# A change to a kernel

A Trainium2 kernel in raw Bass. Each change is traced through the code before it is run; then its result is given, and at the end why.

## The inputs

From the reference program:

~~~python
D_MODEL = 1024
BATCH = 1
SEQ = 256
DEPTH = 2
GRID_W = 64
CTX_LEN = 256
N_MIXERS = 2
EPS = 1e-6
N_MOD = 6
M_HEADS = 8
M_DK = 64
M_DV = 128
M_CHUNK = 64
M_CONV = 3
M_F_BIAS = 3.5
H_HEADS = 8
H_DK = 128
H_DV = 128
H_CHUNK = 32
FFN_HIDDEN = 2816
N_EXPERTS = 8
TOP_K = 2
EXPERT_HIDDEN = 2816
F32 = jnp.float32
kernel_name = 'hybrid_mlstm_hgrn2_moe_dit'
_drawn_inputs = setup_inputs
def setup_inputs(seed: int = 0) -> dict:
    key = jax.random.key(seed)
    keys = jax.random.split(key, 24)
    D = D_MODEL
    n_even = (DEPTH + 1) // 2
    n_odd = DEPTH // 2
    m_in = 2 * M_HEADS * M_DK + 2 * M_HEADS * M_DV + 4 * M_HEADS
    h_in = 3 * H_HEADS * H_DK + 2 * H_HEADS * H_DV
    def nrm(k, shape, scale):
        return jax.random.normal(k, shape, jnp.float32) * scale
    gate_offset = jnp.tile(jnp.array([0.0, M_F_BIAS, 0.0, M_F_BIAS], jnp.float32)[:, None], (1, M_HEADS))
    return {
        'x': nrm(keys[0], (BATCH, SEQ, D), 1.0),
        'c': nrm(keys[1], (BATCH, D), 1.0),
        'ctx': nrm(keys[2], (BATCH, CTX_LEN, D), 1.0),
        'c_ctx': nrm(keys[3], (D,), 1.0),
        'mod_w': nrm(keys[4], (DEPTH, D, N_MOD * D), 0.5 * D ** -0.5),
        'mod_b': nrm(keys[5], (DEPTH, N_MOD * D), 0.02),
        'norm_g': 1.0 + nrm(keys[6], (DEPTH, 4, D), 0.1),
        'm_w_in': nrm(keys[7], (n_even, D, m_in), D ** -0.5),
        'm_b_gate': gate_offset + nrm(keys[8], (n_even, 4, M_HEADS), 0.5),
        'm_w_conv': nrm(keys[9], (n_even, M_CONV, 2 * M_HEADS * M_DK), M_CONV ** -0.5),
        'm_g_head': 1.0 + nrm(keys[10], (n_even, M_HEADS * M_DV), 0.1),
        'm_w_out': nrm(keys[11], (n_even, M_HEADS * M_DV, D), (M_HEADS * M_DV) ** -0.5),
        'h_w_in': nrm(keys[12], (n_odd, D, h_in), D ** -0.5),
        'h_b_f': nrm(keys[13], (n_odd, 2, H_HEADS * H_DK), 0.1),
        'h_lb_raw': nrm(keys[14], (n_odd, 2, H_HEADS * H_DK), 1.0),
        'h_g_head': 1.0 + nrm(keys[15], (n_odd, H_HEADS * H_DV), 0.1),
        'h_w_out': nrm(keys[16], (n_odd, H_HEADS * H_DV, D), (H_HEADS * H_DV) ** -0.5),
        'f_w_gu': nrm(keys[17], (n_even, D, 2 * FFN_HIDDEN), D ** -0.5),
        'f_w_down': nrm(keys[18], (n_even, FFN_HIDDEN, D), FFN_HIDDEN ** -0.5),
        'e_w_router': nrm(keys[19], (n_odd, D, N_EXPERTS), D ** -0.5),
        'e_b_router': nrm(keys[20], (n_odd, N_EXPERTS), 0.01),
        'e_w_gu': nrm(keys[21], (n_odd, N_EXPERTS, D, 2 * EXPERT_HIDDEN), D ** -0.5),
        'e_w_down': nrm(keys[22], (n_odd, N_EXPERTS, EXPERT_HIDDEN, D), EXPERT_HIDDEN ** -0.5),
    }
def setup_inputs(seed=0):
    import zlib
    import numpy as np
    out = dict(_drawn_inputs(seed))
    spreads = {}
    factors = {'h_b_f': 2.876, 'e_b_router': 8.0}
    for name, (base, spread) in spreads.items():
        noise = np.random.default_rng([zlib.crc32(name.encode()), seed]).standard_normal(out[name].shape)
        drawn = base * np.exp(spread * noise) if base else spread * noise
        out[name] = jnp.asarray(drawn.astype(out[name].dtype))
    for name, factor in factors.items():
        out[name] = (out[name] * factor).astype(out[name].dtype)
    return out
~~~

## The kernel

This version passes the check below. Parts that the changes do not touch are left out, as marked.

~~~python
from contextlib import ExitStack
import concourse.bass as bass
from concourse import mybir
from concourse.alu_op_type import AluOpType as ALU
F32 = mybir.dt.float32
F32R = mybir.dt.float32r
I32 = mybir.dt.int32
U8 = mybir.dt.uint8
ACT = mybir.ActivationFunctionType
AX = mybir.AxisListType
P = 128
D = 1024
KD = D // P
CTX, LAT = 256, 256
T = CTX + LAT
NT = T // P
# ... lines 17 to 20 left out
DV = 128
# ... lines 22 to 29 left out
W_PIECE = KD * P
# ... lines 31 to 34 left out
RING = 2
SLOT = KD * HALF
# ... lines 37 to 62 left out
        self.count = [0] * RING
# ... lines 64 to 123 left out
class Background:
# ... lines 125 to 127 left out
    def __init__(self, k, sem):
        self.k, self.nc = k, k.nc
        self.loaded = [sem(f"bg_loaded{i}") for i in range(BG_RING)]
        self.used, self.summed, self.taken = sem("bg_used"), sem("bg_summed"), sem("bg_taken")
        self.bias_in, self.gain_in, self.cleared = sem("bg_bias_in"), sem("bg_gain_in"), sem("bg_cleared")
        self.first_op, self.first_step, self.gains_before = [0], [0], [0]
# ... lines 134 to 149 left out
    def load(self, sp, i):
        q, c = i // KD, i % KD
        layer, m = self.MODS[q]
        if c == 0:
            if q in self.CLEARED:
                sp.wait_ge(self.cleared, self.CLEARED[q])
            if q:
                sp.wait_ge(self.used, self.ops_through((q - 1) * KD))
            sp.dma_start(self.bias_rows[q][0:1, :], self.k.a["mod_b"][layer:layer + 1, m * D:(m + 1) * D]).then_inc(self.bias_in, 16)
        if i >= BG_RING:
            sp.wait_ge(self.used, self.ops_through(i - BG_RING))
        sp.dma_start(self.slot(i), self.k.a["mod_w"][layer, c * P:(c + 1) * P, m * D:(m + 1) * D]).then_inc(self.loaded[i % BG_RING], 16)
# ... lines 162 to 166 left out
    def op(self, dve, i, n):
# ... lines 168 to 172 left out
        if c == 0:
            if n == 0:
                dve.wait_ge(self.bias_in, 16 * (q + 1))
                if q in self.ACC_BEFORE:
                    dve.wait_ge(self.summed, self.first_step[self.ACC_BEFORE[q] + 1])
# ... lines 178 to 182 left out
    def item(self, dve, i):
        for n in range(len(self.streams(i // KD))):
            self.op(dve, i, n)
    def sum(self, pe, q, n, bank, taken):
        k, streams = self.k, self.streams(q)
        pe.wait_ge(self.used, self.first_op[q + 1])
        if taken:
            pe.wait_ge(self.taken, taken)
        if self.is_gate(q):
            j, half = streams[n // 2], n % 2
            last = self.nc.tensor.matmul(k.ps[:, bank, :], k.ones[:, :], self.acc[q][j][:, half * HALF:(half + 1) * HALF],
                                         start=True, stop=True)
        else:
            for j in streams:
                for c in range(KD):
                    last = self.nc.tensor.matmul(k.ps[:, bank, 2 * c + j:2 * c + j + 1], self.acc[q][j][:, c * P:(c + 1) * P],
                                                 k.ones[:, 0:1], start=True, stop=True)
        last.then_inc(self.summed, 1)
    def take(self, dve, q, n, bank):
        k, streams = self.k, self.streams(q)
        layer, m = self.MODS[q]
        dve.wait_ge(self.summed, self.first_step[q] + n + 1)
        if self.is_gate(q):
            dve.wait_ge(self.gain_in, 16 * self.gains_before[q + 1])
            j, half = streams[n // 2], n % 2
            gate = k.gate[:, m // 3, j, half * HALF:(half + 1) * HALF]
            self.nc.vector.tensor_tensor(gate, gate, k.ps[:, bank, :], ALU.mult).then_inc(self.taken, 1)
        else:
            j0, j1 = streams[0], streams[-1] + 1
            self.nc.vector.tensor_copy(k.mod_cols[:, m, :, j0:j1],
                                       k.ps[:, bank, 0:2 * KD].rearrange("p (c j) -> p c j", j=2)[:, :, j0:j1]).then_inc(self.taken, 1)
    def scale(self, dve, q):
        layer, m = self.MODS[q]
        dve.wait_ge(self.taken, self.first_step[q + 1])
        mod_scale(self.k, layer, m // 3)
class SideVector:
    def __init__(self, k, m):
# ... lines 220 to 222 left out
        self.added, self.summed, self.taken = k.sem("side_added"), k.sem("side_summed"), k.sem("side_taken")
# ... lines 224 to 232 left out
    def load(self, sp, c):
        if c >= 2:
            sp.wait_ge(self.scaled, 2 * (c - 1))
        sp.dma_start(self.slots[c % 2], self.k.a["mod_w"][0, c * P:(c + 1) * P, self.m * D:(self.m + 1) * D]).then_inc(self.loaded[c % 2], 16)
    def multiply(self, act, n):
# ... lines 238 to 242 left out
        self.nc.scalar.activation(self.product, self.slots[c % 2], ACT.Copy, scale=self.k.c_cols[:, c, j:j + 1]).then_inc(self.scaled, 1)
# ... lines 244 to 252 left out
    def sum(self, pe, bank):
        pe.wait_ge(self.added, 2 * KD)
        for j in range(2):
            for c in range(KD):
                last = self.nc.tensor.matmul(self.k.ps[:, bank, 2 * c + j:2 * c + j + 1], self.acc(j)[:, c * P:(c + 1) * P],
                                             self.k.ones[:, 0:1], start=True, stop=True)
        last.then_inc(self.summed, 1)
    def take(self, dve, bank):
        dve.wait_ge(self.summed, 1)
        self.nc.vector.tensor_copy(self.k.mod_cols[:, self.m, :, :],
                                   self.k.ps[:, bank, 0:2 * KD].rearrange("p (c j) -> p c j", j=2)).then_inc(self.taken, 1)
# ... lines 264 to 269 left out
def opening(k):
# ... lines 271 to 283 left out
    with nc.Block() as block:
        @block.sync
        def _(sp):
            def unit(n):
# ... lines 288 to 323 left out
        def _(act):
# ... lines 325 to 352 left out
            nc.scalar.activation(k.rms[:, 0:NT], k.ssq[:, 0:NT], ACT.Sqrt, bias=k.eps[:, 0:1], scale=1.0 / D).then_inc(root, 1)
# ... lines 354 to 363 left out
        def _(pe):
# ... lines 365 to 371 left out
            def turn_row(n):
                pe.wait_ge(row_copied, n + 1)
                for c in range(4):
                    at = (4 * n + c) * 2
# ... lines 376 to 448 left out
def norm_in(k, name, which, tiles, column_major=False, u_cols=None):
    u_cols = k.u_cols if u_cols is None else u_cols
# ... lines 451 to 453 left out
    t0, t1 = tiles[0], tiles[-1] + 1
# ... lines 455 to 462 left out
    with nc.Block() as block:
        @block.scalar
        def _(act):
# ... lines 466 to 468 left out
            act.wait_ge(squared, len(tiles))
            nc.scalar.activation(k.rms[:, t0:t1], k.ssq[:, t0:t1], ACT.Sqrt, bias=k.eps[:, 0:1],
                                 scale=1.0 / D).then_inc(root, 1)
            for c in range(1, KD, 2):
                act.wait_ge(turned, c + 1)
                for j in streams:
                    src, dst = views(c, j)
                    nc.scalar.activation(dst, src, ACT.Identity, bias=k.mod_cols[:, 3 * which, c, j:j + 1],
                                         scale=k.mod_scale[:, which, c, j:j + 1])
        @block.vector
        def _(dve):
            dve.wait_ge(root, 1)
            nc.vector.reciprocal(k.rstd[:, t0:t1], k.rms[:, t0:t1]).then_inc(recip, 1)
# ... lines 482 to 499 left out
def residual_scalar(k, act, r, tiles, copies, summed=None):
    nc = k.nc
    if copies:
        for n, i in enumerate(tiles):
            act.wait_ge(r.ready, r.ready_value(i, 0))
            nc.scalar.activation(k.tok[:, i, 0:HALF], k.ps[:, r.bank(i, 0), :], ACT.Copy).then_inc(r.copied_a, 1)
    for n, i in enumerate(tiles):
# ... lines 507 to 513 left out
        nc.scalar.activation(k.rms[:, i:i + 1], k.ssq[:, i:i + 1], ACT.Sqrt, bias=k.eps[:, 0:1],
                             scale=1.0 / D).then_inc(r.root, 1)
def residual_vector(k, dve, r, tiles, which, copies):
    nc = k.nc
    if copies:
        for n, i in enumerate(tiles):
            dve.wait_ge(r.ready, r.ready_value(i, 1))
            nc.vector.tensor_copy(k.tok[:, i, HALF:D], k.ps[:, r.bank(i, 1), :]).then_inc(r.copied_b, 1)
# ... lines 522 to 528 left out
def residual_sems(k, name, bank, ready_value):
    r = Names()
    r.bank, r.ready_value = bank, ready_value
# ... lines 532 to 534 left out
class TileTail:
    def __init__(self, k, name, gate, norm, banks, u, column_major, t0=0):
        self.k, self.nc, self.gate, self.norm, self.banks, self.u, self.column_major = k, k.nc, gate, norm, banks, u, column_major
# ... lines 538 to 540 left out
        self.links, self.t0 = 0, t0
# ... lines 542 to 545 left out
    def root_of_y(self, act, i, rest=None):
        k = self.k
        self.nc.scalar.activation(k.rms[:, i:i + 1], k.ssq[:, i:i + 1], ACT.Sqrt, bias=k.eps[:, 0:1] if rest is None else rest,
                                  scale=1.0 / D).then_inc(self.root, 1)
    def squares_of_resid(self, act, i):
        k = self.k
        act.wait_ge(self.added, i - self.t0 + 1)
        self.nc.scalar.activation(k.tok[:, i, :], k.resid[:, i, :], ACT.Square, accum_out=k.ssq2[:, i:i + 1]).then_inc(self.squared2, 1)
        act.wait_ge(self.squared2, i - self.t0 + 1)
        self.nc.scalar.activation(k.rms2[:, i:i + 1], k.ssq2[:, i:i + 1], ACT.Sqrt, bias=k.eps[:, 0:1], scale=1.0 / D).then_inc(self.root2, 1)
    def normalize(self, act, i):
        k = self.k
        act.wait_ge(self.recip2, i - self.t0 + 1)
        self.nc.scalar.activation(k.tok[:, i, :], k.resid[:, i, :], ACT.Copy, scale=k.rstd2[:, i:i + 1]).then_inc(self.normed, 1)
    def into_resid(self, dve, i, parts):
        k, nc = self.k, self.nc
        dve.wait_ge(self.root, i - self.t0 + 1)
# ... lines 563 to 572 left out
    def reciprocal(self, dve, i):
        k = self.k
        dve.wait_ge(self.root2, i - self.t0 + 1)
        self.nc.vector.reciprocal(k.rstd2[:, i:i + 1], k.rms2[:, i:i + 1]).then_inc(self.recip2, 1)
    def turn(self, pe, i):
        k = self.k
        pe.wait_ge(self.normed, i - self.t0 + 1)
# ... lines 580 to 589 left out
    def shifted_by_scalar(self, act, j):
        k = self.k
        act.wait_ge(self.turned, 2 * j + 2 - self.t0)
        for c in range(KD // 2, KD):
            src, dst = self.column(c, j)
            self.nc.scalar.activation(dst, src, ACT.Identity, bias=k.mod_cols[:, 3 * self.norm, c, j:j + 1],
                                      scale=k.mod_scale[:, self.norm, c, j:j + 1])
    def shifted_by_vector(self, dve, j):
        k = self.k
        dve.wait_ge(self.turned, 2 * j + 2 - self.t0)
# ... lines 600 to 603 left out
class Pieces:
    def __init__(self, k, name, u0, kinds, jobs, ready, high, low, u_raw=None, late=None):
        self.nc, self.s, self.u0, self.kinds, self.jobs, self.ready = k.nc, k.stream, u0, kinds, jobs, ready
        self.high, self.low, self.u_raw, self.late = high, low, u_raw, late or {}
# ... lines 608 to 610 left out
        self.count = 4 * len(kinds)
# ... lines 612 to 620 left out
    def parts(self, p):
        high, low = self.late[p] if p in self.late else (self.high[p % 2], self.low[p % 2])
        return self.view(high, p), self.view(low, p)
    def done(self, p):
        if self.by_rows(p) and p % 4 < 3:
            return self.rows_used, sum(self.by_rows(i) and i % 4 < 3 for i in range(p + 1))
        return self.ready, (self.jobs[p // 4][-1] if self.by_rows(p) else self.jobs[p // 4][p % 4]) + 1
    def split_high(self, act, p):
        if p >= self.count:
# ... lines 630 to 632 left out
        if p >= 2 and p not in self.late:
            act.wait_ge(*self.done(p - 2))
        self.nc.scalar.activation(self.parts(p)[0], self.raw(p), ACT.Copy).then_inc(self.high_done, 1)
    def split_low(self, dve, p):
        if p >= self.count:
# ... lines 638 to 641 left out
    def split_u_high(self, act):
        for c in range(KD):
            self.nc.scalar.activation(self.k.u_high[:, c, :], self.u_raw[:, c, :], ACT.Copy).then_inc(self.u_high_done, 1)
            if c in (1, 3):
                self.split_high(act, c // 2)
    def split_u_low(self, dve):
        for c in range(KD):
            dve.wait_ge(self.u_high_done, c + 1)
            self.nc.vector.tensor_tensor(self.k.u_low[:, c, :], self.u_raw[:, c, :], self.k.u_high[:, c, :].bitcast(F32),
# ... lines 651 to 653 left out
def mlstm_in(k):
# ... lines 655 to 659 left out
    units = 7
    jobs = [list(range(4 * u, 4 * u + 4)) for u in range(6)]
    w = Pieces(k, "m", u0 + 1, ["columns"] * 2 + ["rows"] * 2 + ["columns"] * 2, jobs, job_ready, k.m_parts_high, k.m_parts_low, k.u_raw)
# ... lines 663 to 670 stand in the diff
        def _(sp):
            bg.load_gain(sp, 0)
            for i in range(2):
                bg.load(sp, i)
            side.load(sp, 1)
            s.send(sp, u0 + 3)
            side.load_bias(sp)
            side.load(sp, 0)
            s.send(sp, u0 + 4)
            for c in (2, 3):
                side.load(sp, c)
            for r in range(5, 24):
                if r % 4 == 1:
                    s.send(sp, u0 + 4 + r // 4)
                if r in loads_at:
                    bg.load(sp, loads_at[r])
                if r in (6, 8, 10, 12):
                    side.load(sp, r // 2 + 1)
        @block.tensor
        def _(pe):
            s.arrived(pe, u0)
            w_gate = rows_of(4 * HEADS)(s.slot(u0))
            for c in range(KD):
                last = nc.tensor.matmul(k.ps[0:32, 0, :], w_gate[:, c, :], k.u_raw[:, c, :], start=(c == 0), stop=(c == KD - 1))
            last.then_inc(gates_ready, 1)
            def bank_free(r):
                if r >= 12:
                    pe.wait_ge(job_copied, r - 3)
                elif r >= 4:
# ... lines 700 to 730 left out
            for r in range(24):
                (rows_piece if w.by_rows(r) else columns_piece)(r)
                if r == 0:
                    pe.wait_ge(gates_copied, 2)
                    for g in range(2):
                        nc.tensor.matmul(k.ps[0:16, 6 + g, :], k.gate_sel[0:32, 2 * g, :], k.gates_f[0:32, :],
                                         start=True, stop=False)
# ... lines 738 to 747 stand in the diff
                    pe.wait_ge(scan_ready, 1)
                    for q, src in enumerate((k.scan_a, k.scan_a_rev, k.scan_e, k.scan_e_rev)):
                        for i in range(NT):
# ... lines 751 to 754 left out
        def _(act):
            def gates():
# ... lines 757 to 759 left out
                nc.scalar.activation(k.scan_t[0:16, :], k.scan_t[0:16, :], ACT.Exp, scale=-1.0).then_inc(act_own, 1)
                act.wait_ge(act_own, 2)
                nc.scalar.activation(k.scan_t[0:16, :], k.scan_t[0:16, :], ACT.Ln, bias=1.0).then_inc(scan_input, 1)
            def copy(r):
# ... lines 764 to 766 left out
                elif r < 16:
# ... lines 768 to 771 left out
                else:
# ... lines 773 to 775 left out
                    elif r == 20:
                        act.wait_ge(side.summed, 1)
                    nc.scalar.activation(k.o_cols[:, r - 16, :], k.ps[:, 1 + r % 4, :], ACT.Sigmoid).then_inc(job_copied, 1)
            w.split_u_high(act)
            for r in range(24):
# ... lines 781 to 783 left out
                elif r % 4 < 3:
# ... lines 785 to 793 left out
                if r == 15:
                    act.wait_ge(exp_ready, 1)
                    nc.scalar.activation(k.scan_e[0:16, :], k.scan_e[0:16, :], ACT.Exp, scale=-1.0).then_inc(act_own, 1)
# ... lines 797 to 802 left out
        def _(dve):
# ... lines 804 to 822 left out
            for r in range(8):
# ... lines 824 to 837 left out
                if r == 3:
                    scan()
                if r in items_at:
# ... lines 841 to 849 stand in the diff
            for dst, src in ((k.scan_a_rev, k.scan_a), (k.scan_m_rev, k.scan_m), (k.scan_e_rev, k.scan_e)):
                last = nc.vector.tensor_copy(dst[0:16, :].rearrange("p (s t) -> p s t", s=2),
                                             src[0:16, :].rearrange("p (s t) -> p s t", s=2)[:, :, ::-1])
# ... lines 853 to 861 stand in the diff
                nc.vector.tensor_copy(k.a_cols[:, :, 8 * d:8 * d + 8], c[:, 0, d, :, 8 * d:8 * d + 8])
                nc.vector.tensor_copy(k.e_cols[:, :, 8 * d:8 * d + 8], c[:, 1, d, :, 8 * d:8 * d + 8])
SEEN = {0: [(0, 4), (1, 4), (2, 4), (3, 4)], 1: [(0, 4), (0, 4), (2, 3), (2, 4)]}
# ... lines 865 to 871 left out
def mlstm_heads(k):
# ... lines 873 to 882 left out
    with nc.Block() as block:
        @block.tensor
        def _(pe):
            def scores(h):
# ... lines 887 to 889 left out
                for j in range(NT):
                    bank, col = score_cols(j)
                    t0 = 0 if j < 2 else 256
                    last = nc.tensor.matmul(k.ps[:, bank, col + t0:col + T], k.qk[base:base + 64, 4 + h // 2, j * P:(j + 1) * P],
                                            k.qk[base:base + 64, h // 2, t0:T], start=True, stop=True)
# ... lines 895 to 904 left out
            def values(n):
# ... lines 906 to 909 left out
                for i in range(NT):
                    js = SOURCES[d][i]
                    for m, j in enumerate(js):
# ... lines 913 to 919 left out
            for n in range(turns):
                if n % 2 == 0 and n:
                    scores(n // 2)
                    spread_m(n)
# ... lines 924 to 931 stand in the diff
            def squares_of(h):
                act.wait_ge(added, h + 1)
                if h >= 2:
                    act.wait_ge(squares, NT * (h - 1))
                for i in range(NT):
                    at = ((h % 2) * NT + i) * DV
                    nc.scalar.activation(k.junk[:, at:at + DV], k.tok[:, i, h * DV:(h + 1) * DV], ACT.Square,
                                         accum_out=k.head_sum[:, i * HEADS + h:i * HEADS + h + 1]).then_inc(squares, 1)
            nc.scalar.activation(k.m_pick[0:16, :], k.ident[0:16, 0:16], ACT.Copy).then_inc(m_split, 1)
            for d, src in enumerate((k.scan_m, k.scan_m_rev)):
                act.wait_ge(m_split, 2 * d + 1)
                nc.scalar.activation(k.m_high[0:16, d, :], src[0:16, :], ACT.Copy).then_inc(m_split, 1)
            for n in range(turns):
# ... lines 945 to 948 left out
                for j in range(NT):
                    t0, t1 = (x * P for x in SEEN[d][j])
                    if n:
                        act.wait_ge(probs, 4 * (n - 1) + j + 1)
                    nc.scalar.activation(decay[:, j, t0:t1], k.ps[:, 3 + d, t0:t1], ACT.Exp, scale=-1.0,
# ... lines 954 to 957 left out
            nc.scalar.activation(sums, sums, ACT.Sqrt, bias=k.eps[:, 0:1], scale=1.0 / DV).then_inc(rooted, 1)
        @block.vector
        def _(dve):
            chain = Chain(dve, own)
            for d, src in enumerate((k.scan_m, k.scan_m_rev)):
                dve.wait_ge(m_split, 2 * d + 2)
                nc.vector.tensor_tensor(k.m_low[0:16, d, :], src[0:16, :], k.m_high[0:16, d, :].bitcast(F32), ALU.subtract).then_inc(m_split, 1)
            def weigh(n):
# ... lines 966 to 969 left out
                for j in range(NT):
                    t0, t1 = (x * P for x in SEEN[d][j])
                    bank, col = score_cols(j)
                    dve.wait_ge(weighed, 4 * n + j + 1)
                    nc.vector.scalar_tensor_tensor(out=prob[:, n % 2, j, t0:t1], in0=k.ps[:, bank, col + t0:col + t1],
                                                   scalar=SHIFT, in1=decay[:, j, t0:t1], op0=ALU.mult,
# ... lines 976 to 987 left out
                nc.vector.tensor_tensor(part[:, d, :].rearrange("p (i c) -> p i c", i=NT), out[:, :, 0:DV],
                                        den.unsqueeze(2).to_broadcast([P, NT, DV]), ALU.mult).then_inc(summed, 1)
            for n in range(turns):
# ... lines 991 to 1000 stand in the diff
            chain.link(nc.vector.reciprocal(sums, sums))
            for i in range(NT):
                scale_heads(k, nc.vector, i, i, 0, HEADS - 1)
        @block.gpsimd
        def _(pool):
# ... lines 1006 to 1010 left out
            for n in range(turns):
                d = n % 2
                pool.wait_ge(probs, 4 * n + 4)
                flat = k.u_area[:, d * NT * T:(d + 1) * NT * T]
                diag = bass.AP(flat.tensor, flat.offset, [list(flat.ap[0]), [T + P, NT], [1, P]])
                sign = 1 if d == 0 else -1
                pool.affine_select(out=diag, in_=diag, compare_op=ALU.is_ge, fill=0.0, base=0,
                                   pattern=[[0, NT], [sign, P]], channel_multiplier=-sign).then_inc(masked, 1)
# ... lines 1019 to 1025 stand in the diff
    squared, rooted, normed = k.sem(name + "_hsq"), k.sem(name + "_hroot"), k.sem(name + "_hnormed")
# ... lines 1027 to 1033 stand in the diff
    sums_of = lambda n: k.head_sum[:, n * HEADS:(n + 1) * HEADS]
    split_behind = (0, 2, 5, 7)
    h_cols = k.big[:, 0:KD * T].rearrange("p (c t) -> p c t", c=KD)
# ... lines 1037 to 1042 stand in the diff
                sp.wait_ge(w.low_done, 4)
                load_expert_unit(k, sp, 0, 0)
                sp.wait_ge(w.low_done, 8)
                load_expert_unit(k, sp, 0, 1)
                load_expert_unit(k, sp, 0, 2)
        @block.scalar
        def _(act):
            if heads_scaled:
                h = HEADS - 1
                for i in tiles:
# ... lines 1053 to 1056 left out
                nc.scalar.activation(sums, sums, ACT.Sqrt, bias=k.eps[:, 0:1], scale=1.0 / DV).then_inc(rooted, 1)
            else:
                for n, i in enumerate(tiles):
                    nc.scalar.activation(k.sq[:, n, :], k.tok[:, i, :], ACT.Square).then_inc(squared, 1)
                for n in range(n_t):
                    act.wait_ge(own, n + 1)
                    nc.scalar.activation(sums_of(n), sums_of(n), ACT.Sqrt, bias=k.eps[:, 0:1], scale=1.0 / DV).then_inc(rooted, 1)
            for h in range(HEADS):
                act.wait_ge(cols_copied, h + 1)
                nc.scalar.activation(k.u_high[:, h, col0:col0 + width], h_cols[:, h, col0:col0 + width], ACT.Copy).then_inc(w.u_high_done, 1)
                if h in split_behind:
                    w.split_high(act, split_behind.index(h))
            for p in range(len(split_behind), w.count):
                w.split_high(act, p)
            for n, i in enumerate(tiles):
# ... lines 1072 to 1076 left out
            rest = k.ssq_b[:, t0:t0 + n_t]
            nc.scalar.activation(rest, rest, ACT.Identity, bias=k.eps[:, 0:1], scale=1.0 / D).then_inc(rest_ready, 1)
            act.wait_ge(rest_ready, 1)
            def squares_of_y(i):
                n = i - t0
# ... lines 1082 to 1087 left out
            squares_of_y(t0)
            for i in tiles[1:]:
# ... lines 1090 to 1094 left out
            tail.squares_of_resid(act, tiles[-1])
            tail.normalize(act, tiles[-1])
            tail.shifted_by_scalar(act, 1)
        @block.vector
        def _(dve):
# ... lines 1100 to 1111 left out
            if not heads_scaled:
# ... lines 1113 to 1116 left out
                for n, i in enumerate(tiles):
# ... lines 1118 to 1121 left out
            for h in range(HEADS):
                dve.wait_ge(turned, h + 1)
                src, gate, dst = k.ps[:, 4 + h % 4, 0:width], gate_of(h), h_cols[:, h, col0:col0 + width]
                if column_major:
# ... lines 1126 to 1128 left out
                nc.vector.scalar_tensor_tensor(out=dst, in0=src, scalar=k.vcol[:, gain0 + h:gain0 + h + 1], in1=gate,
                                               op0=ALU.mult, op1=ALU.mult).then_inc(cols_copied, 1)
                if h:
                    low(h - 1)
                if h in split_behind:
                    w.split_low(dve, split_behind.index(h))
# ... lines 1135 to 1143 stand in the diff
                tail.into_resid(dve, i, y_of(i))
            if n_t == NT:
                tail.shifted_by_vector(dve, 0)
            tail.reciprocal(dve, tiles[-1])
            tail.shifted_by_vector(dve, 1)
        @block.tensor
        def _(pe):
            def turn(h):
                if h >= 4:
                    pe.wait_ge(cols_copied, h - 3)
                if heads_scaled and h == HEADS - 1:
                    pe.wait_ge(normed, n_t)
                for n, i in enumerate(tiles):
# ... lines 1157 to 1159 left out
            if not heads_scaled:
# ... lines 1161 to 1175 left out
            for p in range(4):
                pe.wait_ge(w.low_done, p + 1)
                for i in tiles:
# ... lines 1179 to 1181 left out
                if p < 3:
                    last.then_inc(w.rows_used, 1)
                if p < 2:
# ... lines 1185 to 1194 stand in the diff
    nc, s, u0 = k.nc, k.stream, k.plan["f_up"]
    chunks = [min(F_GROUP, FC - f) for f in range(0, FC, F_GROUP)]
    units = [c // 2 + -(-c // 4) for c in chunks]
# ... lines 1198 to 1218 left out
    def late(g, c, p):
        return g == last_g and p >= 2 * c + LATE
    def piece(area, g, c, p):
        if late(g, c, p):
            return (k.fd_high if area is k.fw_high else k.fd_low)[:, p - 2 * c - LATE, :]
        b = area[:, (p % W_BUFS) * W_PIECE:(p % W_BUFS + 1) * W_PIECE]
# ... lines 1225 to 1227 left out
    for g, c in enumerate(chunks):
# ... lines 1229 to 1232 left out
    sent_at = {at - 2: n for n, at in last_of.items()}
    bg = k.bg
# ... lines 1235 to 1237 left out
    loads_at = {2 * y - 3: (16 + y,) for y in range(2, two_ops + 2)}
    loads_at.update({at: tuple(i + 2 for i in items if i + 2 < 56) for at, items in ones_at.items()})
    SUMS = {(1, 2): (2, ((0, 6), (1, 7)), 0), (1, 4): (2, ((2, 6), (3, 7)), bg.first_step[2] + 2),
            (1, 10): (3, ((0, 6),), bg.first_step[3]), (2, 2): (4, ((0, 6),), 0), (2, 10): (5, ((0, 6), (1, 7)), bg.first_step[5])}
    with nc.Block() as block:
        @block.sync
        def _(sp):
            bg.load_gain(sp, 2)
            for i in (16, 17):
                bg.load(sp, i)
            for at in range(sum(3 * c for c in chunks)):
                if at in sent_at:
                    s.send(sp, u0 + sent_at[at] + RING + 1)
                for i in loads_at.get(at, ()):
                    bg.load(sp, i)
                if at == 2 * two_ops:
                    sp.wait_ge(bg.taken, bg.first_step[3])
                    bg.load_gain(sp, 5)
        @block.tensor
        def _(pe):
            pe.nop().then_inc(used, W_BUFS)
            def group(g, c):
                for p in range(2 * c):
                    q, side = p // 2, p % 2
                    bank = 2 * (q % 3) + side
                    if q < 3:
                        pe.wait_ge(y_added, g * 8 + (bank + 1))
# ... lines 1265 to 1275 left out
                    if (g, p) in SUMS:
                        m, steps_banks, taken = SUMS[g, p]
# ... lines 1278 to 1280 left out
                for f in range(LATE if g == last_g else c):
# ... lines 1282 to 1285 left out
                    for i in range(NT):
                        if f == 0 and i < 3:
                            pe.wait_ge(mult_done, g * F_GROUP + (2 + max(q for q in range(c) if q % 3 == i) + 1))
                        elif f == 0 and g:
                            pe.wait_ge(bg.taken, bg.first_step[4 if g == 1 else 6])
# ... lines 1291 to 1331 left out
        def _(act):
            def split(g, c, p):
# ... lines 1334 to 1336 left out
                act.wait_ge(used, W_BUFS + g * per + 2 * c if late(g, c, p) else g * per + (p + 1))
# ... lines 1338 to 1348 left out
            for m in range(KD):
                nc.scalar.activation(k.u_high[:, m, :], k.u_raw[:, m, :], ACT.Copy).then_inc(u_high, 1)
# ... lines 1351 to 1375 left out
        def _(dve):
# ... lines 1377 to 1400 left out
            def post_and_mod(g, c, p):
                post(g, c, p)
                at = g * per + p
# ... lines 1404 to 1413 left out
            for m in range(KD):
                dve.wait_ge(u_high, m + 1)
                nc.vector.tensor_tensor(k.u_low[:, m, :], k.u_raw[:, m, :], k.u_high[:, m, :].bitcast(F32), ALU.subtract).then_inc(u_low, 1)
# ... lines 1417 to 1435 left out
def hgrn_in(k):
# ... lines 1437 to 1453 left out
    bg = k.bg
    items_at = {p: 54 + p if p < 10 else 52 + p for p in (*range(2, 10), *range(12, 20))}
# ... lines 1456 to 1461 left out
    with nc.Block() as block:
# ... lines 1463 to 1515 left out
        def _(act):
            def take(n):
                u, kind, i = jobs[n]
                if not by_act[n]:
                    return
                act.wait_ge(ready, n + 1)
                if kind == "f_row":
                    dst = k.f_rows[:, i, u * HALF:(u + 1) * HALF]
                    nc.scalar.activation(dst, k.ps[:, n % BANKS, :], ACT.Sigmoid).then_inc(copied_a, 1)
                elif kind == "f_col":
                    c = (u % 2) * 4 + i
                    col = (u // 2) * KD + c
                    nc.scalar.activation(k.f_cols[:, u // 2, c, :], k.ps[:, n % BANKS, 0:LAT], ACT.Sigmoid,
                                         bias=k.vcol[:, 104 + col:105 + col]).then_inc(copied_a, 1)
                else:
                    c = (u - 8) * 4 + i
                    nc.scalar.activation(k.g_cols(c), k.ps[:, n % BANKS, 0:LAT], ACT.Sigmoid).then_inc(copied_a, 1)
# ... lines 1533 to 1548 left out
        def _(dve):
            chain = Chain(dve, own)
            def take(n):
                u, kind, i = jobs[n]
                if kind == "f_row":
                    dve.wait_ge(*freed(n))
                    f = k.f_rows[:, i, u * HALF:(u + 1) * HALF]
                    kk = k.k_rows[:, i, u * HALF:(u + 1) * HALF]
                    chain.link(nc.vector.scalar_tensor_tensor(out=kk, in0=f, scalar=-1.0, in1=lb[:, u * HALF:(u + 1) * HALF],
                                                              op0=ALU.add, op1=ALU.mult))
                    chain.link(nc.vector.tensor_tensor(f, f, kk, ALU.subtract))
                    chain.link(nc.vector.tensor_scalar(kk, f, -1.0, 1.0, ALU.mult, ALU.add))
                    nc.vector.tensor_scalar(f, f, 2.0 ** -63, None, ALU.max).then_inc(f_made, 2)
                elif kind == "f_col":
                    dve.wait_ge(*freed(n))
                    c = (u % 2) * 4 + i
                    col = (u // 2) * KD + c
                    f = k.f_cols[:, u // 2, c, :]
                    nc.vector.tensor_scalar(f, f, k.lb_rest[:, col:col + 1], k.lb_col[:, col:col + 1], ALU.mult, ALU.add)
                elif kind == "v":
                    dve.wait_ge(ready, n + 1)
                    nc.vector.tensor_copy(k.v_rows[:, i, (u - 4) * HALF:(u - 3) * HALF], k.ps[:, n % BANKS, :]).then_inc(copied_v, 1)
                elif kind == "q":
                    dve.wait_ge(ready, n + 1)
                    nc.vector.tensor_copy(k.q_cols[:, (u - 6) * 4 + i, :], k.ps[:, n % BANKS, 0:LAT]).then_inc(copied_v, 1)
# ... lines 1574 to 1645 left out
def hgrn_pairs(k):
    nc = k.nc
    q_made, k_made, q_grown, k_grown, ends_made = (k.sem("hp_" + n) for n in ("q_made", "k_made", "q_grown", "k_grown", "ends_made"))
    paired, taken, sum_made, joined = (k.sem("hp_" + n) for n in ("paired", "taken", "sum_made", "joined"))
# ... lines 1650 to 1660 left out
    with nc.Block() as block:
        @block.tensor
        def _(pe):
            for level in range(-1, LEVELS + 1):
                for g in range(2):
# ... lines 1666 to 1673 left out
                    if n >= 4:
                        pe.wait_ge(taken, 2 * (n - 3))
                    for i in range(2):
                        bank = (n % 4) * 2 + i
# ... lines 1678 to 1690 left out
        def _(dve):
# ... lines 1692 to 1695 left out
            def take(level, g):
                n = (level + 1) * 2 + g
                for i in range(2):
                    bank = (n % 4) * 2 + i
                    dve.wait_ge(paired, 2 * n + i + 1)
                    src = k.ps[:, bank, :].rearrange("p (h t) -> p h t", h=G)
                    near, cross = k.pair_near[:, g, i, :, :], k.pair_cross[:, g, i, :, :]
                    if level < 0:
                        nc.vector.tensor_tensor(near, src, k.ident[:, :].unsqueeze(1).to_broadcast([P, G, P]),
                                                ALU.mult).then_inc(taken, 1)
                    elif level < LEVELS:
                        dve.wait_ge(taken, 2 * (n - 2) + i + 1)
                        nc.vector.copy_predicated(near, k.level_mask[:, level, :].unsqueeze(1).to_broadcast([P, G, P]),
                                                  src).then_inc(taken, 1)
                    else:
                        nc.vector.tensor_copy(cross, src).then_inc(taken, 1)
# ... lines 1712 to 1884 left out
def experts(k):
# ... lines 1886 to 1927 left out
    with nc.Block() as block:
# ... lines 1929 to 2038 left out
        def _(act):
# ... lines 2040 to 2058 left out
            def y_high(pieces, half):
                act.wait_ge(S.used, pieces + E_BUFS)
                nc.scalar.activation(k.ey_high[:, half * HALF:(half + 1) * HALF], k.ps[:, 4 + half, :], ACT.Copy,
                                     scale=k.list_weight[:, 0:1]).then_inc(S.y_high, 1)
            for p in range(E_BUFS):
                split(0, p)
            with act.Fori(0, n) as ps_:
# ... lines 2066 to 2068 left out
                nc.scalar.activation(k.list_weight[:, 0:1], k.slot_no[:, 0:1], ACT.Copy, scale=0.0).then_inc(S.pcleared, 1)
# ... lines 2070 to 2097 left out
        def _(dve):
# ... lines 2099 to 2112 left out
            def take(m):
                dve.wait_ge(S.list_turned, m + 1)
                for c in range(KD):
                    last = nc.vector.tensor_scalar(k.list_raw[:, c, :], k.ps[:, 4 + c // 4, (c % 4) * P:(c % 4 + 1) * P],
                                                   k.mod_scale[:, 1, c, 1:2], k.mod_cols[:, 3, c, 1:2], ALU.mult, ALU.add)
                last.then_inc(S.list_made, 1)
# ... lines 2119 to 2129 left out
            def y_low(count, half):
                dve.wait_ge(S.y_high, count)
# ... lines 2132 to 2134 left out
            def add(count, half):
                for i in range(2):
                    dve.wait_ge(S.scattered, count + i + 2)
# ... lines 2138 to 2200 left out
def hybrid_mlstm_hgrn2_moe(nc, a, out, stages=99):
    with ExitStack() as stack:
# ... lines 2203 to 2217 left out
        k.ones, k.ident, k.before, k.after = (sb(n, [P, P]) for n in ("ones", "ident", "before", "after"))
# ... lines 2219 to 2240 left out
        def at(name, words, first, dtype=F32):
            return nc.alloc_sbuf_tensor_at(name, [P, words], dtype, offset=base + 4 * first)[:, :]
        chunked = lambda area: area.rearrange("p (c t) -> p c t", c=KD)
        k.u_area = at("u_area", KD * T, 0)
        k.u_cols = k.u_area.rearrange("p (c t) -> p c t", c=KD)
        k.u_high, k.u_low = chunked(at("u_high", KD * T, 0, F32R)), chunked(at("u_low", KD * T, KD * T, F32R))
        k.ring = at("ring", RING * SLOT, 2 * KD * T)
        bg_at = 2 * KD * T + RING * SLOT
# ... lines 2249 to 2251 left out
        big_at = bg_at + 4 * D
        k.big = at("big", big_words, big_at)
        k.u_raw = chunked(k.big[:, KD * T:2 * KD * T])
# ... lines 2255 to 2262 left out
        k.o_cols = k.big[:, KD * T:2 * KD * T].rearrange("p (c t) -> p c t", c=KD)
        k.vaug = k.big[:, 2 * KD * T:big_words].rearrange("p (i h c) -> p i h c", i=NT, h=HEADS)
        k.sq = k.big[:, 2 * KD * T:2 * KD * T + NT * D].rearrange("p (i n) -> p i n", i=NT)
        k.late_rows = at("late_rows", 4 * D, big_at + 2 * KD * T, F32R)
# ... lines 2267 to 2271 left out
        k.g_cols = lambda c: k.gate[:, c // 4, 0, (c % 4) * LAT:(c % 4 + 1) * LAT]
# ... lines 2273 to 2280 left out
        k.m_pick = at("m_pick", 16, KD * T + 4 * T, F32R)
# ... lines 2282 to 2298 left out
        k.first_units = [k.u_area, at("first_unit1", KD * T, KD * T), bg_area, k.big[:, 0:KD * T]]
        k.bg = Background(k, lambda name: stack.enter_context(nc.semaphore(name)))
        near, far = ({j: bg_area[:, (2 + j) * D:(3 + j) * D] for j in range(2)}, {j: k.ex[:, (2 + j) * D:(3 + j) * D] for j in range(2)})
        k.bg.acc = {q: far if q in (3, 5) else {1: near[0]} if q >= 6 else near for q in range(9)}
        k.bias_zero = k.gate[:, 1, 0, :]
        k.bg.bias_rows = {q: k.bias_zero if q < 2 else k.junk if q < 7 else near[1] for q in range(9)}
        words = 4 * NT * D
        resid_first, tok_first, ex_first, junk_first = ((resid_at - base + n * words) // 4 for n in (0, 1, 3, 4))
        spare = big_at + big_words
        m_parts = [at(f"m_part{n}", W_PIECE, first, F32R) for n, first in
                   enumerate((tok_first + HALF, tok_first + HALF + D, tok_first + HALF + 2 * D, spare))]
        h_parts = [at(f"h_part{n}", W_PIECE, first, F32R) for n, first in
                   enumerate((resid_first, resid_first + D, junk_first, spare))]
        k.out_parts = [at(f"out_part{n}", W_PIECE, (resid_at - base + 3 * words) // 4 + n * W_PIECE, F32R) for n in range(4)]
        k.m_parts_high, k.m_parts_low, k.h_high, k.h_low = m_parts[:2], m_parts[2:], h_parts[:2], h_parts[2:]
        area = {}
        def place_tokens():
            first_word = (resid_at - base) // 4
            k.tok_high = at("tok_high", 2 * D, first_word + 2 * NT * D, F32R).rearrange("p (i n) -> p i n", i=2)
            k.tok_low = at("tok_low", 2 * D, first_word + NT * D + 2 * D, F32R).rearrange("p (i n) -> p i n", i=2)
        def place_ring():
            assert E_RING * E_SLOT == RING * SLOT + 4 * D
            k.e_ring = at("e_ring", E_RING * E_SLOT, 2 * KD * T)
            k.e_loaded = [sem(f"e_loaded{i}") for i in range(E_RING)]
        def place_experts():
            for first, end, group in ((0, 2 * KD * T, (("w_high3", E_PIECE, F32R), ("e_hid", 2 * HALF, F32), ("hid_h", FC * P, F32R),
                                                       ("list_h", KD * P, F32R), ("list_l", KD * P, F32R))),
                                      (big_at, spare + D, (*((f"w_high{b}", E_PIECE, F32R) for b in range(3)),
# ... lines 2327 to 2331 left out
                for name, words, dtype in group:
                    area[name] = at(name, words, first, dtype)
# ... lines 2334 to 2339 left out
            k.list_h, k.list_l, k.hid_h, k.hid_l = (area[n].rearrange("p (c t) -> p c t", t=P) for n in ("list_h", "list_l", "hid_h", "hid_l"))
        CLEAR_AT = 4
        order = [
# ... lines 2343 to 2357 stand in the diff
        ]
        for n, stage in enumerate(order[:stages]):
            stage()
            if n == CLEAR_AT:
                nc.clear_and_free_semaphores(list(stage_sems))
# ... lines 2363 to 2382 left out
~~~

## The check

Each version is built for the chip and then run in the instruction-level simulator with its race detector on. The run must end, and the outputs must be finite and agree with the reference within bounds. A version can fail by a data race, a semaphore race, a deadlock, NaN or inf, wrong values, a read of memory that it has not written, or a refusal by the build. The simulator fills memory that was never written with NaN and refuses most reads of bytes that still belong to an earlier tile.

## Change 1, to the kernel above

~~~diff
--- before.py
+++ after.py
@@ -663,8 +663,8 @@
     s.release[u0] = (gates_ready, 1)
     pre = k.junk
     bg = k.bg
-    items_at = {r: r - 5 if r < 13 else r - 8 for r in (*range(5, 13), *range(16, 24))}
-    loads_at = {r: r - 3 if r < 13 else r - 6 for r in (*range(5, 13), *range(16, 22))}
+    items_at = {r: r - 9 for r in range(9, 17)}
+    loads_at = {r: r - 7 for r in range(9, 15)}
     side = SideVector(k, 3)
     with nc.Block() as block:
         @block.sync
@@ -738,10 +738,10 @@
                         last = nc.tensor.matmul(k.ps[0:16, 6 + g, :], k.gate_sel[0:32, 2 * g + 1, :], k.gates_b[0:32, :],
                                                 start=False, stop=True)
                     last.then_inc(picked, 1)
-                if r == 14:
+                if r == 18:
                     for n, bank in enumerate((5, 6, 7, 0)):
                         bg.sum(pe, 0, n, bank, 0)
-                if r == 18:
+                if r == 19:
                     pe.wait_ge(bg.taken, bg.first_step[1])
                     side.sum(pe, 5)
                 if r == 20:
@@ -841,9 +841,6 @@
                     bg.item(dve, items_at[r])
             for r in range(8, 18):
                 w.split_low(dve, r + 2)
-                if r == 15:
-                    for n, bank in enumerate((5, 6, 7, 0)):
-                        bg.take(dve, 0, n, bank)
                 if r in items_at:
                     bg.item(dve, items_at[r])
             dve.wait_ge(act_own, 3)
@@ -853,9 +850,11 @@
             last.then_inc(scan_ready, 1)
             for r in range(18, 24):
                 w.split_low(dve, r + 2)
+                if r == 18:
+                    for n, bank in enumerate((5, 6, 7, 0)):
+                        bg.take(dve, 0, n, bank)
                 if r == 20:
                     side.take(dve, 5)
-                bg.item(dve, items_at[r])
             dve.wait_ge(cols_ready, 1)
             c = k.ps[:, 0, 0:256].rearrange("p (q r i h) -> p q r i h", q=2, r=2, h=16)
             for d in range(2):
@@ -924,8 +923,6 @@
                     spread_m(n + 1)
                 if n:
                     values(n - 1)
-                if n == 3:
-                    k.bg.sum(pe, 1, 0, 7, 0)
             values(turns - 1)
         @block.scalar
         def _(act):
@@ -991,10 +988,6 @@
                 weigh(n)
                 if n:
                     finish(n - 1)
-                if n == 5:
-                    k.bg.take(dve, 1, 0, 7)
-                elif n == 6:
-                    k.bg.scale(dve, 1)
             finish(turns - 1)
             dve.wait_ge(rooted, 1)
             sums = head_sums(k, 0, HEADS - 1)
@@ -1019,7 +1012,7 @@
                 if d == 1 and n > 1:
                     add(n // 2 - 1)
             add(HEADS - 1)
-def mixer_out(k, name, unit, tiles, gain0, gate_of, column_major, heads_scaled, late_high, late_low, u_next):
+def mixer_out(k, name, unit, tiles, gain0, gate_of, column_major, heads_scaled, u_next, vector=None):
     nc, s, u0 = k.nc, k.stream, k.plan[unit]
     n_t = len(tiles)
     t0 = tiles[0]
@@ -1027,7 +1020,8 @@
     turned, cols_copied, own = k.sem(name + "_hturned"), k.sem(name + "_hcols"), k.sem(name + "_hown")
     first_half, first_squared, rest_ready = k.sem(name + "_first_half"), k.sem(name + "_first_squared"), k.sem(name + "_rest_ready")
     tail = TileTail(k, name + "_tail", 0, 1, k.ps.rearrange("p (b j t) n -> p j b t n", b=2, j=2), u_next, False, t0)
-    late = {4 + q: (late_high[:, q * W_PIECE:(q + 1) * W_PIECE], late_low[:, q * W_PIECE:(q + 1) * W_PIECE]) for q in range(4)}
+    late = {6 + q: tuple(k.late_rows[:, n * W_PIECE:(n + 1) * W_PIECE] for n in (2 * q, 2 * q + 1)) for q in range(2)}
+    bg = k.bg
     w = Pieces(k, name, u0, ["rows"] * 2, [range(n_t), range(n_t, 2 * n_t)], first_half, k.out_parts[:2], k.out_parts[2:], late=late)
     width = n_t * P
     col0 = t0 * P
@@ -1037,6 +1031,9 @@
     with nc.Block() as block:
         @block.sync
         def _(sp):
+            if vector:
+                for i in range(vector * KD, (vector + 1) * KD):
+                    bg.load(sp, i)
             s.send(sp, u0 + 2 + RING)
             if column_major:
                 load_expert_unit(k, sp, 0, 3)
@@ -1135,9 +1132,15 @@
                 if heads_scaled and h == 1:
                     last_head()
             low(HEADS - 1)
-            for p in range(len(split_behind), w.count):
+            items = list(range(vector * KD, (vector + 1) * KD)) if vector else []
+            for n, p in enumerate(range(len(split_behind), w.count)):
+                for i in items[2 * n:2 * n + 2]:
+                    bg.item(dve, i)
                 w.split_low(dve, p)
             y_of = lambda i: [k.ps[:, i, :], k.ps[:, 4 + i, :]]
+            if vector:
+                bg.take(dve, vector, 0, 7)
+                bg.scale(dve, vector)
             tail.into_resid(dve, t0, y_of(t0))
             for i in tiles[1:]:
                 tail.reciprocal(dve, i - 1)
@@ -1185,10 +1188,14 @@
                     turn(2 * p + 4)
                     turn(2 * p + 5)
             for i in tiles:
+                if vector and i == tiles[-1]:
+                    pe.wait_ge(bg.taken, bg.first_step[vector + 1])
                 for p in range(4, 8):
                     pe.wait_ge(w.low_done, p + 1)
                     last = products(p, i)
                 last.then_inc(tail.ready, 1)
+                if vector and i == t0:
+                    bg.sum(pe, vector, 0, 7, 0)
             for i in tiles:
                 tail.turn(pe, i)
 def feed_forward(k):
@@ -2343,15 +2350,13 @@
             lambda: opening(k),
             lambda: mlstm_in(k),
             lambda: mlstm_heads(k),
-            lambda: mixer_out(k, "mo", "m_out", range(NT), 88, lambda h: k.o_cols[:, h, :], False, True,
-                              k.late_rows, at("late_m", 4 * D, bg_at, F32R), k.u_raw),
+            lambda: mixer_out(k, "mo", "m_out", range(NT), 88, lambda h: k.o_cols[:, h, :], False, True, k.u_raw, 1),
             lambda: feed_forward(k),
             lambda: hgrn_in(k),
             lambda: hgrn_state(k),
             lambda: hgrn_pairs(k),
             lambda: hgrn_values(k),
-            lambda: (place_ring(), mixer_out(k, "ho", "h_out", (2, 3), 96, k.g_cols, True, False, k.late_rows,
-                                            at("late_h", 4 * D, big_at + KD * T, F32R), k.u_cols)),
+            lambda: (place_ring(), mixer_out(k, "ho", "h_out", (2, 3), 96, k.g_cols, True, False, k.u_cols)),
             lambda: (place_tokens(), routing(k)),
             lambda: (place_experts(), experts(k)),
             lambda: finish(k),
~~~

### Trace

1. Hunks in order.
 - mlstm_in tables: `items_at` becomes items 0..7 at r=9..16; `loads_at` becomes loads 2..7 at r=9..14.
 - Tensor queue of mlstm_in: `bg.sum` of vector 0 (banks 5, 6, 7, 0) moves from r=14 to r=18; `side.sum` (bank 5) from r=18 to r=19.
 - Vector queue of mlstm_in: `bg.take` of vector 0 moves from r=15 to r=18; the unconditional `bg.item` of r=18..23 goes.
 - mlstm_heads: sum, take and scale of vector 1 (bank 7) go.
 - mixer_out: new `vector`; `late` shrinks to pieces 6 and 7, both halves in `late_rows`; SP loads items 8..15; the vector queue runs them, then take and scale; the tensor queue sums into bank 7 after tile `t0` and waits for `taken` before the last tile.
 - Stage list: `late_m` and `late_h` go; "mo" gets vector 1.

2. Are all items of vector 0 run once? KD is 8. The vector loops are range(8), range(8,18) and range(18,24); r=9..16 lies in the middle one, under `if r in items_at`. Items 0..7 run once. The unconditional lookup `items_at[r]` for r=18..23 would now raise a KeyError, but it is removed. Loads: SP sends 0 and 1 first, then 2..7.

3. Can SP and the vector queue lock? FF's first loads (16, 17) and its two-ahead table indicate a ring of two. Load r-7 waits for item r-9, which the vector queue runs at the same r. The old load r-3 waited for item r-5, also at the same r. `side.load` at sp r=10 and 12 therefore stands behind the same vector iteration as before, and at r=6 and 8 behind less. Hand run: r=9, load 2 waits for item 0 (vector r=9), whose load went at the start; r=12, load 5 waits for item 3; r=14, load 7 waits for item 5, run at vector r=14. Item 7 at r=16 then has its data. No cycle.

4. Tensor at r=18..20. `sum` waits `used` for all of vector 0, given at vector r=16, before tensor needs the later pieces. At r=19 tensor waits `bg.taken >= first_step[1]`, which is 4: two streams times two halves, matching the four banks listed. Those takes come on the vector queue at r=18 behind `split_low(20)`, which needs piece 20's high part. Its buffer guard is `done(18)`, and job 18 precedes tensor's r=18 sums. Does ScalarE block first? Its wait on `side.summed` stands in `copy(20)`; tensor supplies it at r=19. Piece 20 itself is demanded by tensor only at r=20. `scan_ready` is issued before vector r=18. The vector queue's `side.take` at r=20 follows `split_low(22)`, whose high part may sit behind copy(20), whose wait on `side.summed` is already fed by r=19. The exact placement of split_high on ScalarE is left out, but none of these places needs a later one.

5. Banks in mlstm_in. Printed jobs use `1 + r % 4`, banks 1..4. Banks 6 and 7 held the gate picks, read by scan at vector r=3, before the `used` counts that tensor waits for. Bank 5 gets `side.sum` only after all four takes. Bank 0 gets the scan columns at r=20, also behind that wait. No two engines meet in a bank.

6. Does vector 1 keep its inputs until mixer_out? `load` for i=8 puts the bias in row 0 of `bias_rows[1]`, which is `gate[:, 1, 0, :]`, after item 0 finished; the sum over partitions wants the other rows zero. The printed tail uses gate index 0, and the gain for `gate[:, 1]` is loaded in feed_forward (`load_gain(sp, 2)`). No printed line of heads or mixer_out writes this row. Allocations at 2273 to 2298 are left out, so scratch there cannot be excluded by print alone.

7. Slots and accumulator. `near` is `bg_area[:, 2*D:4*D]`. The old "late_m" lay on all 4*D words at `bg_at`, which would collide with the accumulator and whatever slots lie there; the change drops it in the same diff. In the second mixer_out `vector` is None, so the e_ring placed over ring and bg_area meets no background load. Vector 0's sums have completed a stage earlier, so overwriting `near` is safe.

8. The late pieces. `late_rows` has 4*D = 4096 words and W_PIECE is 1024: piece 6 takes 0..1023 and 1024..2047, piece 7 takes 2048..3071 and 3072..4095. Exact fit. For "ho", `k.sq` shares these words: tiles n=0 and 1 are words 0..2047. ScalarE waits `own` for both reductions before the head loop and so before split_high(6); split_low(6) on the vector queue follows high_done, so it inherits that guard. For "mo" the words were `vaug`, last used in mlstm_heads.

9. Pieces 4 and 5 now fall to `out_parts`. split_high(4) waits `done(2)`, that is `rows_used >= 3`, raised by tensor at p=0, 1, 2. split_high(5) waits `done(3)`: `first_half >= n_t` through `jobs[0][-1] + 1`. Both come from the first half of the products, needing low parts 0..3 (split at h=0, 2, 5, 7) and `low(HEADS - 1)`, all ahead of the new items on the vector queue. split_low follows high_done, so it inherits the guard. The buffers lie in the `ex` words; the outputs of the Square steps at 1072 to 1087 are left out, while the printed tail writes squares into `k.tok`. Nothing printed writes `ex` there.

10. Mixer loads. SP: 8, 9, then 10 waits for item 8, up to 15 waits for item 13. The vector queue runs 8, 9 before split_low(4), 10, 11 before 5, 12, 13 before 6, 14, 15 before 7. Items wait only for loads. `s.send` comes afterwards and is delayed, but the loads never wait on it. Its units lie past the two units of `Pieces`; no product here needs them if they serve the next stage, as the number suggests.

11. The bank 7 sum. Earlier bank 7 held turns h=3 and 7, read by the vector queue. Tensor waits `used` through item 15, which the vector queue issues after that read; the increments come from later instructions in its FIFO. The sum follows tile 0's products, which need low_done 8; the vector queue gives that before `take`. `take` waits `summed` of first_step[1] + 1 = 5. Tile 3, whose second half is bank 7 by `k.ps[:, 4 + i, :]`, starts after `taken` reaches 5. Could tile 3's half-sum already be in bank 7? The first half is `k.ps[:, i, :]`, banks 0..3. So the sum's start flags clear no live group, the hazard that the Trainium skill's PSUM page describes for bits cleared over a whole bank.

12. `scale` waits for `taken`, then writes `mod_scale[:, 1]`. Its reader `shifted_by_scalar` waits `turned`, which needs `normed`, which needs `recip2`, issued after scale on the vector queue. The Trainium skill's PSUM page gives that queue as strict FIFO. `mod_cols[:, 3]` came from side.take earlier. Removing the old scale leaves no reader before this one: feed_forward uses the tail's result.

13. Weighing. Counts of `used`, `summed` and `taken` end at the same values before feed_forward as before, and `Background` semaphores live outside `stage_sems`. Riskiest new access is the sum into bank 7 in the middle of the second half; `pe.wait_ge(bg.taken, bg.first_step[vector + 1])` closes it against tile 3. Residual doubt lies in unseen scratch in `ex` and the bias row. The forecast is a pass.

Verdict before the run: it passes the check (chance of passing: 80 in 100).

### Result

The version passed the check.

## Why change 1 passed

A near version deadlocked:

~~~text
DeadlockException: Deadlock detected!
simulate(): machine quiescent with 11 timeline(s) still parked — deadlock:
  Core 0: DVE waits for SP, SP waits for DVE.
  The program has branches, so an instruction said to be still to come may never run.
  Core 0: DVE is stuck at I-2561 (EventSemaphore, just before kernel.py:180): bg_loaded0 (Sem103) is 80 and must be >= 96. SP I-2386 (DMACopy, kernel.py:161) would add 16, but comes 2 instructions after I-2383, where SP is stuck; 30 more instructions would add to it.
[cut]
~~~

From that version to this one:

~~~diff
--- before.py
+++ after.py
@@ -1033,10 +1033,7 @@
         def _(sp):
             if vector:
-                for i in range(vector * KD, vector * KD + 2):
+                for i in range(vector * KD, (vector + 1) * KD):
                     bg.load(sp, i)
             s.send(sp, u0 + 2 + RING)
-            if vector:
-                for i in range(vector * KD + 2, (vector + 1) * KD):
-                    bg.load(sp, i)
             if column_major:
                 load_expert_unit(k, sp, 0, 3)
~~~

The easiest place to break is the SP queue in `mixer_out`. The vector queue runs items 8 and 9, `split_low(4)`, items 10 and 11, `split_low(5)`, and so on. The ring send `s.send(sp, u0 + 2 + RING)` must wait until an earlier unit has been consumed. In this version `for i in range(vector * KD, (vector + 1) * KD)` puts all eight loads before that send. Each load from 10 on waits only for an item two back, so loads and items advance together; the send comes last.

The near version put loads 10 to 15 after the send. Its message fits exactly: `bg_loaded0` is 80, which is five even loads (0, 2, 4, 6, 8), and DVE needs 96, which is load 10. SP is stuck two instructions before that load and waits for DVE. That wait is the send's: only the send stands between loads 9 and 10, and load 10's own wait, for item 8, is already met when DVE stands at item 10. It is probably freed by a later `split_low`, which stands behind item 10; the send's body is left out. The rule, from the code and the message: a load must not queue behind a wait that its own consumer's later work satisfies.

The new PSUM use is covered too: `pe.wait_ge(bg.taken, bg.first_step[vector + 1])` keeps the last tile out of bank 7 until the take is done.

On a chip. No chip run of this version is shown, and a pass in the simulator leaves that open.

The trace in hindsight. Step 10 decided it: loads before the send, never waiting on it. False: step 7, "a stage earlier": `mlstm_heads` lies between, so vector 0's sums end two stages before `mixer_out`. Step 10, "Items wait only for loads": `op` also has `dve.wait_ge(self.summed, ...)` for vectors in `ACC_BEFORE`, whose contents are left out; vector 0's sums would already meet it.

Step 3 inferred the background ring of two; the near message's 80 confirms it. Step 10 guessed that the sent units serve the next stage, steps 6 and 9 that unseen scratch stays clear, and step 12 the index that `MODS` gives `scale`. The pass settles these doubts for the simulator only.

To carry over. When background loads are moved into a stage whose same queue also sends ring units, check that no load stands behind a send whose slot is freed only after the consumer of that load has gone on.
